# A change to a kernel

A Trainium2 kernel in Tile. Each change is traced through the code before it is run; then its result is given, and at the end why.

## The inputs

From the reference program:

~~~python
D_MODEL = 1024
BATCH = 1
SEQ = 2048
DEPTH = 1
DEC_BATCH = 8
DEC_SEQ = 8
PAST_LEN = 8192
PAGE_SIZE = 128
HEAD_DIM = 64
ATTN_WIDTH = D_MODEL // 2
N_HEADS = ATTN_WIDTH // HEAD_DIM
N_KV_HEADS = N_HEADS // 4
GROUP = N_HEADS // N_KV_HEADS
KV_WIDTH = N_KV_HEADS * HEAD_DIM
WINDOW = 128
BLOCK = WINDOW
POOL_WIDTH = D_MODEL - ATTN_WIDTH
POOL_WINDOWS = (2, 4, 8, 16)
N_POOL_GROUPS = len(POOL_WINDOWS)
POOL_GROUP_WIDTH = POOL_WIDTH // N_POOL_GROUPS
POOL_HIST = max(POOL_WINDOWS) - 1
IN_WIDTH = ATTN_WIDTH + 2 * KV_WIDTH + POOL_WIDTH
N_MEM = 256
N_CROSS_HEADS = 4
CROSS_HEAD_DIM = D_MODEL // N_CROSS_HEADS
D_FF = 4 * D_MODEL
RMS_EPS = 1e-5
NEG_INF = -1e30
kernel_name = 'hymba_swa_sink_pool_memxattn_step'
_drawn_inputs = setup_inputs
def setup_inputs(seed: int = 0) -> dict:
    key = jax.random.key(seed)
    ks = jax.random.split(key, 26)
    f32 = jnp.float32
    def nrm(k, shape, scale=1.0):
        return jax.random.normal(k, shape, f32) * scale
    def gain(k, shape):
        return 1.0 + 0.05 * jax.random.normal(k, shape, f32)
    return {
        'x_prompt': nrm(ks[0], (BATCH, SEQ, D_MODEL)),
        'x_sample': nrm(ks[1], (DEC_BATCH, DEC_SEQ, D_MODEL)),
        'cache_win_k': nrm(ks[2], (DEPTH, DEC_BATCH, WINDOW, N_KV_HEADS, HEAD_DIM)),
        'cache_win_v': nrm(ks[3], (DEPTH, DEC_BATCH, WINDOW, N_KV_HEADS, HEAD_DIM)),
        'state_pool': nrm(ks[4], (DEPTH, DEC_BATCH, POOL_HIST, POOL_WIDTH)),
        'cache_mem_k': nrm(ks[5], (DEPTH, DEC_BATCH, N_MEM, N_CROSS_HEADS, CROSS_HEAD_DIM)),
        'cache_mem_v': nrm(ks[6], (DEPTH, DEC_BATCH, N_MEM, N_CROSS_HEADS, CROSS_HEAD_DIM)),
        'mem_prompt': nrm(ks[7], (BATCH, N_MEM, D_MODEL)),
        'g_mix': gain(ks[8], (DEPTH, D_MODEL)),
        'w_in': nrm(ks[9], (DEPTH, D_MODEL, IN_WIDTH), D_MODEL ** -0.5),
        'attn_sinks': nrm(ks[10], (DEPTH, N_HEADS)),
        'w_pool': nrm(ks[11], (DEPTH, N_POOL_GROUPS, POOL_GROUP_WIDTH, POOL_GROUP_WIDTH), POOL_GROUP_WIDTH ** -0.5),
        'pool_scale': gain(ks[12], (DEPTH, POOL_WIDTH)),
        'w_out': nrm(ks[13], (DEPTH, D_MODEL, D_MODEL), D_MODEL ** -0.5),
        'g_cross': gain(ks[14], (DEPTH, D_MODEL)),
        'g_mem': gain(ks[15], (DEPTH, D_MODEL)),
        'w_cq': nrm(ks[16], (DEPTH, D_MODEL, D_MODEL), D_MODEL ** -0.5),
        'w_ck': nrm(ks[17], (DEPTH, D_MODEL, D_MODEL), D_MODEL ** -0.5),
        'w_cv': nrm(ks[18], (DEPTH, D_MODEL, D_MODEL), D_MODEL ** -0.5),
        'w_co': nrm(ks[19], (DEPTH, D_MODEL, D_MODEL), D_MODEL ** -0.5),
        'g_ffn': gain(ks[20], (DEPTH, D_MODEL)),
        'w_up': nrm(ks[21], (DEPTH, D_MODEL, D_FF), D_MODEL ** -0.5),
        'w_down': nrm(ks[22], (DEPTH, D_FF, D_MODEL), D_FF ** -0.5),
        'g_final': gain(ks[23], (D_MODEL,)),
    }
def setup_inputs(seed=0):
    import zlib
    import numpy as np
    out = dict(_drawn_inputs(seed))
    spreads = {}
    factors = {'g_cross': 8.0}
    for name, (base, spread) in spreads.items():
        noise = np.random.default_rng([zlib.crc32(name.encode()), seed]).standard_normal(out[name].shape)
        drawn = base * np.exp(spread * noise) if base else spread * noise
        out[name] = __import__('jax').numpy.asarray(drawn.astype(out[name].dtype))
    for name, factor in factors.items():
        out[name] = (out[name] * factor).astype(out[name].dtype)
    return out
~~~

## The kernel

This version passes the check below. Parts that the changes do not touch are left out, as marked.

~~~python
from collections import deque
from contextlib import ExitStack
import concourse.bass as bass
import concourse.tile as tile
from concourse import mybir
from concourse.masks import make_identity
from concourse._compat import with_exitstack
F32 = mybir.dt.float32
F32R = mybir.dt.float32r
AF = mybir.ActivationFunctionType
ALU = mybir.AluOpType
P = 128
NB = 384
SEQ = 2048
NTOK = SEQ + 64
EPS = 1e-5
NEG = -1e30
SLOPE = [2.0 ** -(h + 1) for h in range(8)]
POOLW = (2, 4, 8, 16)
SBLOCKS = [
    [(0, 384, 0), (384, 384, 0)],
    [(768, 256, 0), (1024, 256, 64)],
    [(1280, 384, 0), (1664, 384, 0)],
]
V_GMIX, V_GMEM, V_GCROSS, V_GFFN, V_GFINAL = 0, 8, 16, 24, 32
V_PSC, V_SINK, V_SINKS = 40, 44, 52
V_N = 54
C_D, C_DS, C_RC, C_QSC, C_SLS = 0, 256, 640, 704, 708
C_N = 710
class Slots:
    def __init__(self, tiles):
        self.free = deque(tiles)
        self.ids = {id(t) for t in tiles}
    def get(self):
        return self.free.popleft()
    def put(self, *ts):
        for t in ts:
            assert id(t) in self.ids
            self.free.append(t)
@with_exitstack
def kernel_body(ctx: ExitStack, tc: tile.TileContext, io, nW=12, nF=6, nT=8):
    nc = tc.nc
    pool = ctx.enter_context(tc.tile_pool(name="sb", bufs=1))
    psp = ctx.enter_context(tc.tile_pool(name="ps", bufs=1, space=bass.MemoryType.PSUM))
    drp = ctx.enter_context(tc.tile_pool(name="dr", bufs=1, space=bass.MemoryType.DRAM))
    def sb(name, cols, dt=F32):
        return pool.tile([P, cols], dt, name=name, tag=name)
    ACTS = Slots([sb(f"act{i}", 4 * NB, F32R) for i in range(16)])
    WS = Slots([sb(f"w{i}", 1024, F32R) for i in range(nW)])
    FS = Slots([sb(f"f{i}", 1024) for i in range(nF)])
    TS = Slots([sb(f"t{i}", 448) for i in range(nT)])
    XT = [sb("x0", 3136), sb("x1", 3584)]
    MM = Slots([psp.tile([P, 512], F32, name=f"mm{i}", tag=f"mm{i}") for i in range(4)])
    AUX = Slots([psp.tile([P, 512], F32, name=f"aux{i}", tag=f"aux{i}") for i in range(4)])
    wo_s = drp.tile([8, P, 512], F32, name="wo_s", tag="wo_s")
    a_s = drp.tile([2, 4, P, 1024], F32, name="a_s", tag="a_s")
    b_s = drp.tile([8, P, 1024], F32, name="b_s", tag="b_s")
    x_s = drp.tile([P, 8, 64], F32, name="x_s", tag="x_s")
    ident = sb("ident", P)
    make_identity(nc, ident)
    ones = sb("ones", P)
    nc.vector.memset(ones[:], 1.0 / 1024.0)
    eps = sb("eps", 1)
    nc.vector.memset(eps[:], EPS)
    vec = sb("vec", V_N)
    cst = sb("cst", C_N)
    ucar = sb("ucar", 64)
    ucar_v = ucar[:, 0:60].rearrange("p (g t) -> p g t", t=15)
    nc.vector.memset(ucar[:], 0.0)
    kcar = sb("kcar", P)
    RC = [sb(f"rc{i}", 20) for i in range(2)]
    vt = sb("vt", 1024, F32R)
    VS = Slots([vt[:, 256 * i:256 * i + 256] for i in range(4)])
# ... lines 74 to 76 left out
    def f32(ap):
        return ap.bitcast(F32)
    def rnd(ps, hi, lo, scale=None):
        if scale is None:
            nc.scalar.copy(hi, ps)
            nc.vector.tensor_tensor(lo, ps, f32(hi), ALU.subtract)
        else:
            nc.scalar.activation(hi, ps, AF.Copy, scale=scale)
            nc.vector.scalar_tensor_tensor(lo, ps, scale, f32(hi), ALU.mult, ALU.subtract)
    def k4(t, n=NB):
        return t[:, 0:4 * NB].rearrange("p (k n) -> p k n", n=NB)[:, :, 0:n]
    def w8(t):
        return t[:].rearrange("p (k c) -> p k c", c=P)
    def mm3(ps, ks, Wh, Wl, Hh, Hl, first=True, final=True):
        last = len(ks) - 1
        for i, k in enumerate(ks):
            nc.tensor.matmul(ps, Wh(k), Hh(k), start=first and i == 0, stop=False)
            nc.tensor.matmul(ps, Wh(k), Hl(k), start=False, stop=False)
            nc.tensor.matmul(ps, Wl(k), Hh(k), start=False, stop=final and i == last)
    class Stream:
        def __init__(self):
            self.items = deque()
            self.ready = deque()
            self.resW = 0
            self.resF = 0
        def add(self, key, *raw, eng=None):
            self.items.append((key, raw, eng or nc.vector))
        def emit(self):
            key, raw, eng = self.items.popleft()
            th, tl = WS.get(), WS.get()
            r = FS.get()
            w = 1024 // len(raw)
            for i, src in enumerate(raw):
                nc.sync.dma_start(r[:, w * i:w * i + w], src)
            nc.scalar.copy(th[:], r[:, 0:1024])
            eng.tensor_tensor(tl[:], r[:, 0:1024], f32(th[:]), ALU.subtract)
            FS.put(r)
            self.ready.append((key, th, tl))
        def pump(self):
            while self.items and len(WS.free) - 2 >= self.resW and len(self.ready) < 5:
                if len(FS.free) - 1 < self.resF:
                    break
                self.emit()
        def next(self, key):
            if not self.ready:
                self.emit()
            k, th, tl = self.ready.popleft()
            assert k == key, (k, key)
            self.pump()
            return th, tl
    S = Stream()
    CIN = (0, 1, 2, 3, 4, 5, 6, 8, 7, 9)
    FINC, N1W, N1Q = 2, 7, 4
    N1C = ("ck", 4)
    LW = (0, 6, 6)
    for n in ("ck", "cv"):
        for c in range(8):
            S.add((n, c), io["w" + n][c])
    for c in range(8):
        S.add(("cq", c), io["wcqt"][c])
    for c in range(8):
        S.add(("co", c), io["wco"][c])
    for s in range(3):
        for c in CIN:
            S.add(("in", s, c), io["win"][c])
            if s == 0 and c in (0, 1):
                for g in range(2):
                    S.add(("wop", 2 * c + g), io["wop"][2 * c + g])
        for c in range(8):
            S.add(("wo", s, c), io["woa"][c], wo_s[c])
        for hf in range(2):
            for kp in range(4):
                S.add(("A", s, hf, kp), a_s[hf, kp])
        for c in range(8):
            S.add(("B", s, c), b_s[c])
        for g in range(9):
            for c in range(4):
                if g < 8:
                    S.add(("up", s, g, c), io["wup"][4 * g + c])
            for c in range(4):
                if g > 0:
                    S.add(("dn", s, g - 1, c), io["wdn"][4 * (g - 1) + c])
    class Norm:
        def __init__(self, n, x, on_pe=False, add=None):
            self.n, self.x, self.on_pe, self.add = n, x, on_pe, add or nc.vector
            self.acc = None
            self.pm = AUX.get() if on_pe else None
        def sq(self, k, eng=None):
            n = self.n
            if self.on_pe:
                t = TS.get()
                if eng is None:
                    nc.scalar.activation(t[:, 0:n], self.x(k), AF.Square)
                else:
                    eng.tensor_tensor(t[:, 0:n], self.x(k), self.x(k), ALU.mult)
                nc.tensor.matmul(self.pm[:, 0:n], ones[:], t[:, 0:n], start=k == 0, stop=k == 7)
                TS.put(t)
            elif self.acc is None:
                self.acc = TS.get()
                nc.scalar.activation(self.acc[:, 0:n], self.x(k), AF.Square)
            else:
                t = TS.get()
                nc.scalar.activation(t[:, 0:n], self.x(k), AF.Square)
                self.add.tensor_tensor(self.acc[:, 0:n], self.acc[:, 0:n], t[:, 0:n], ALU.add)
                TS.put(t)
        def fin(self):
            n = self.n
            pm = self.pm
            if not self.on_pe:
                pm = AUX.get()
                tc.keep_in_program_order(nc.tensor.matmul(pm[:, 0:n], ones[:], self.acc[:, 0:n], start=True, stop=True))
                TS.put(self.acc)
            y, t = TS.get(), TS.get()
            nc.scalar.activation(t[:, 0:n], pm[:, 0:n], AF.Ln, bias=eps[:])
            nc.scalar.activation(y[:, 0:n], t[:, 0:n], AF.Exp, scale=-0.5)
            nc.vector.scalar_tensor_tensor(t[:, 0:n], y[:, 0:n], -0.5, y[:, 0:n], ALU.mult, ALU.mult)
            nc.vector.scalar_tensor_tensor(t[:, 0:n], pm[:, 0:n], EPS, t[:, 0:n], ALU.add, ALU.mult)
            nc.vector.scalar_tensor_tensor(y[:, 0:n], t[:, 0:n], 1.5, y[:, 0:n], ALU.add, ALU.mult)
            AUX.put(pm)
            TS.put(t)
            self.r = y
# ... lines 198 to 219 left out
        def apply(self, g, hi, lo, piece=8):
            n = self.n
            for k in range(8):
                if k and k % piece == 0:
                    yield
                t = TS.get()
                nc.vector.scalar_tensor_tensor(t[:, 0:n], self.x(k), vec[:, g + k:g + k + 1], self.r[:, 0:n], ALU.mult, ALU.mult)
                nc.scalar.copy(hi(k), t[:, 0:n])
                nc.vector.tensor_tensor(lo(k), t[:, 0:n], f32(hi(k)), ALU.subtract)
                TS.put(t)
            TS.put(self.r)
    def gain(x, hi, lo, gk):
        nc.scalar.activation(hi, x, AF.Copy, scale=gk)
        nc.vector.scalar_tensor_tensor(lo, x, gk, f32(hi), ALU.mult, ALU.subtract)
    class Act:
        def __init__(self, n, nk=8, more=()):
            self.n, self.nk = n, nk
            w, per = (NB, 4) if n <= NB else (512, 3)
            left = 2 * nk - 2 * len(more)
            self.h = [ACTS.get() for _ in range(-(-left // per))]
            self.t = [t[:, w * i:w * i + w] for t in self.h for i in range(per)][:left]
            self.t += [t[:, 512 * i:512 * i + 512] for t in more for i in range(2)]
        def hi(self, k, c0=0, c1=None):
            return self.t[k][:, c0:self.n if c1 is None else c1]
        def lo(self, k, c0=0, c1=None):
            return self.t[self.nk + k][:, c0:self.n if c1 is None else c1]
        def free(self):
            ACTS.put(*self.h)
            self.h = self.t = None
    class Blk:
        pass
    class FB:
        pass
    def order(nch, head, tail, nb):
        out = []
        for lo_, hi_, outer in ((0, head, True), (head, nch - tail, False), (nch - tail, nch, True)):
            if outer:
                out += [(c, b) for b in range(nb) for c in range(lo_, hi_)]
            else:
                out += [(c, b) for c in range(lo_, hi_) for b in range(nb)]
        return out
    def dense(keys, blks, hi, lo, evac, head=2, tail=3, after=None, piece=8, seq=None, early=False):
        nch = len(keys)
        loaded, left, done = {}, {}, {0: 0, 1: 0}
        fetched = 0
        for c, b in seq or order(nch, head, tail, len(blks)):
            while fetched <= c:
                loaded[fetched] = S.next(keys[fetched])
                left[fetched] = len(blks)
                fetched += 1
            th, tl = loaded[c]
            n = blks[b].n
            ps = MM.get()
            for k in range(8):
                nc.tensor.matmul(ps[:, 0:n], w8(th)[:, k, :], hi(b, k), start=k == 0, stop=False)
                nc.tensor.matmul(ps[:, 0:n], w8(th)[:, k, :], lo(b, k), start=False, stop=False)
                nc.tensor.matmul(ps[:, 0:n], w8(tl)[:, k, :], hi(b, k), start=False, stop=k == 7)
                if k < 7 and k % piece == piece - 1:
                    yield
            if early:
                flush()
                early = False
            evac(c, b, ps)
            MM.put(ps)
            left[c] -= 1
            if left[c] == 0:
                WS.put(th, tl)
            flush()
            done[b] += 1
            if after is not None and done[b] == nch:
                later.append([DEF[b], lambda b=b: after(b)])
            yield
    later = []
    RW = 5
    DEF, DEFF = (1, 1), (2, 2)
    PIECE = ((2, 2), (4, 4), (4, 4))
    PIECE0 = 1
    def flush(all_=False):
        for x in list(later):
            x[0] -= 1
            if all_ or x[0] <= 0:
                later.remove(x)
                g = x[1]()
                if g is None:
                    continue
                if all_:
                    run(g)
                elif next(g, 1) is None:
                    later.append([1, lambda g=g: g])
    def run(g):
        for _ in g:
            pass
    def mix(a, b, ra, rb):
        ea = eb = False
        while not (ea and eb):
            for _ in range(ra):
                if next(a, 1) == 1:
                    ea = True
            for _ in range(rb):
                if next(b, 1) == 1:
                    eb = True
    def put_fold(ps, dsts):
        o = FS.get()
        nc.scalar.copy(o[:, 0:512], ps)
        for dst, src in dsts(o):
            nc.sync.dma_start(dst, src)
        FS.put(o)
    def prep_fold():
        wpr = WS.get()
        nc.sync.dma_start(cst[:], io["cst"])
        wp = FS.get()
        nc.sync.dma_start(wp[:, 0:512], io["wpool"])
        for g in range(4):
            c, sc = slice(P * g, P * g + P), vec[:, V_PSC + g:V_PSC + g + 1]
            nc.scalar.activation(wpr[:, c], wp[:, c], AF.Copy, scale=sc)
            nc.vector.scalar_tensor_tensor(wpr[:, 512 + P * g:640 + P * g], wp[:, c], sc, f32(wpr[:, c]), ALU.mult, ALU.subtract)
        FS.put(wp)
        return wpr
    def fold(g, wpr):
        th, tl = S.next(("wop", g))
        for eh in range(2):
            ps = MM.get()
            mm3(ps[:], [0], lambda k: wpr[:, P * g:P * g + P], lambda k: wpr[:, 512 + P * g:512 + P * g + P],
                lambda k: th[:, 512 * eh:512 * eh + 512], lambda k: tl[:, 512 * eh:512 * eh + 512])
            put_fold(ps[:], lambda o: [(wo_s[4 * eh:4 * eh + 4, :, P * g:P * g + P].rearrange("e p c -> p e c"),
                                        o[:, 0:512].rearrange("p (e c) -> p e c", c=P))])
            MM.put(ps)
        WS.put(th, tl)
        if g == 3:
            WS.put(wpr)
    def prologue():
        S.resW, S.resF = 1, 0
        mx = [XT[1][:, 0:1024], XT[1][:, 1024:2048]]
        mem = lambda k: mx[k // 4][:, 256 * (k % 4):256 * (k % 4 + 1)]
        warm = AUX.get()
        for _ in range(14):
            wu = nc.tensor.matmul(warm[:, 0:P], ones[:], ident[:], start=True, stop=True)
        AUX.put(warm)
        nc.sync.dma_start(vec[:], io["vec"])
        nc.sync.dma_start(mx[0][:, 0:512], io["mem"][:, 0:512])
        S.emit()
        hm = Act(256)
        nm = Norm(256, mem, add=nc.vector)
        for i in range(4):
            if i:
                nc.sync.dma_start(mx[i // 2][:, 512 * (i % 2):512 * (i % 2) + 512], io["mem"][:, 512 * i:512 * (i + 1)])
            for k in range(2 * i, 2 * i + 2):
                g = vec[:, V_GMEM + k:V_GMEM + k + 1]
                nc.scalar.activation(hm.hi(k), mem(k), AF.Copy, scale=g)
                nc.vector.scalar_tensor_tensor(hm.lo(k), mem(k), g, f32(hm.hi(k)), ALU.mult, ALU.subtract)
        S.emit()
        for k in range(8):
            nm.sq(k)
        S.pump()
        def evac(a, dst, c, ps):
            t = TS.get()
            nc.vector.tensor_tensor(t[:, 0:256], ps[:, 0:256], nm.r[:, 0:256], ALU.mult)
            MM.put(ps)
            nc.sync.dma_start(dst[:, 256 * c:256 * (c + 1)], t[:, 0:256])
            rnd(t[:, 0:256], a.hi(c), a.lo(c))
            TS.put(t)
        pend, outs = [], []
        for name, dst in (("ck", io["mk"]), ("cv", io["mv"])):
            a = Act(256)
            outs.append(a)
            for c in range(8):
                th, tl = S.next((name, c))
                ps = MM.get()
                with ExitStack() as held:
                    if (name, c) == ("ck", 0):
                        held.enter_context(tc.issue_after(wu.ins))
                    mm3(ps[:, 0:256], range(8), lambda k: w8(th)[:, k, :], lambda k: w8(tl)[:, k, :], hm.hi, hm.lo)
                WS.put(th, tl)
                pend.append((a, dst, c, ps))
                if name == "ck" and c == FINC:
                    nm.fin()
                if name == "cv" or c >= FINC:
                    while pend:
                        evac(*pend.pop(0))
                flush()
                if (name, c) == N1C:
                    norm1(blk[0][0], N1W)
        TS.put(nm.r)
        hm.free()
        mk, mv = outs
        norm1(blk[0][1], N1Q)
        for c in range(8):
            th, tl = S.next(("cq", c))
            for hf in range(2):
                ps = MM.get()
                for h2 in range(2):
                    ks = [(hf * 2 + h2) * 2, (hf * 2 + h2) * 2 + 1]
                    mm3(ps[:, 256 * h2:256 * h2 + 256], ks, lambda k: w8(th)[:, k, :], lambda k: w8(tl)[:, k, :], mk.hi, mk.lo)
                put_fold(ps[:], lambda o: [(a_s[hf, c // 2, :, 512 * (c % 2):512 * (c % 2) + 512], o[:, 0:512])])
                MM.put(ps)
            WS.put(th, tl)
            flush()
        mk.free()
        for h in range(4):
            w = [S.next(("co", 2 * h)), S.next(("co", 2 * h + 1))]
            for mb in range(2):
                for eh in range(2):
                    ps = MM.get()
                    mm3(ps[:], range(2),
                        lambda k: mv.hi(2 * h + k, mb * P, mb * P + P), lambda k: mv.lo(2 * h + k, mb * P, mb * P + P),
                        lambda k: w[k][0][:, 512 * eh:512 * eh + 512], lambda k: w[k][1][:, 512 * eh:512 * eh + 512])
                    kt = h * 2 + mb
                    put_fold(ps[:], lambda o: [(b_s[4 * eh:4 * eh + 4, :, P * kt:P * kt + P].rearrange("e p c -> p e c"),
                                                o[:, 0:512].rearrange("p (e c) -> p e c", c=P))])
                    MM.put(ps)
                flush()
            WS.put(*w[0], *w[1])
        mv.free()
    def make_blks(s):
        blks = []
        off = 0
        for b, (t0, npr, ns) in enumerate(SBLOCKS[s]):
            bl = Blk()
            bl.s, bl.b, bl.t0, bl.np, bl.ns, bl.n, bl.off = s, b, t0, npr, ns, npr + ns, off
            bl.xo = 8 * (t0 + (64 if s == 2 else 0))
            bl.nf = npr + (64 if (s, b) == (2, 1) else 0)
            nx = max(bl.n, bl.nf)
            off += npr
            bl.xv = XT[b][:, 0:8 * nx].rearrange("p (k n) -> p k n", n=nx)
            bl.x = (lambda bl: lambda k, c0=0, c1=None: bl.xv[:, k, c0:bl.n if c1 is None else c1])(bl)
            bl.xf = (lambda bl: lambda k, c0=0, c1=None: bl.xv[:, k, c0:bl.nf if c1 is None else c1])(bl)
            blks.append(bl)
        return blks
    def norm1(bl, wait=2):
        n = bl.n
        if bl.s == 0:
            xs = []
            load_x(bl)
            nm = Norm(n, bl.x)
        else:
            xs = [FS.get() for _ in range(4)]
            for i in range(4):
                nc.sync.dma_start(xs[i][:, 0:2 * n], io["x"][:, bl.xo + 2 * i * n:bl.xo + 2 * (i + 1) * n])
            nm = Norm(n, lambda k: xs[k // 2][:, n * (k % 2):n * (k % 2) + n])
        for k in range(8):
            nm.sq(k)
        def rest():
            nm.fin()
            bl.h1 = Act(n)
            yield from nm.apply(V_GMIX, bl.h1.hi, bl.h1.lo, PIECE0 if bl.s == 0 else PIECE[0][bl.b])
            FS.put(*xs)
        later.append([wait, rest])
    def load_x(bl):
        nc.sync.dma_start(bl.xv[:, :, 0:bl.n], io["x"][:, bl.xo:bl.xo + 8 * bl.n].rearrange("p (k n) -> p k n", n=bl.n))
        if bl.nf > bl.n:
            nc.sync.dma_start(bl.xv[:, :, bl.n:bl.nf], x_s[:])
    def superblock(s, blks, nxt):
        last, has = s == 2, s == 1
# ... lines 473 to 475 left out
        def put_k(src, kv, d):
            r = slice(64 * kv, 64 * kv + 64)
            o = slice(64 - 64 * kv, 128 - 64 * kv)
            rnd(src, kz[kv][0][r, d], kz[kv][1][r, d])
            nc.scalar.copy(kz[kv][0][o, d], src)
            nc.vector.tensor_tensor(kz[kv][1][o, d], src, f32(kz[kv][0][r, d]), ALU.subtract)
# ... lines 482 to 559 left out
        DSC = (1,)
        late = []
        def tick(all_=False):
            for x in list(late):
                x[0] -= 1
                if x[0] <= 0 or all_:
                    late.remove(x)
                    x[1]()
        def pool_mix(g, bl):
# ... lines 569 to 571 left out
            L = n + w - 1
# ... lines 573 to 584 left out
        def pool_fin(g, bl, src, prev):
# ... lines 586 to 596 left out
            if bl.ns:
                src = us[:, g, :, 16 - w:23]
                L = 8 + w - 1
# ... lines 600 to 621 left out
        def make_v(so):
            pv = AUX.get()
            nc.tensor.transpose(pv[:, 0:P], v32[:, so:so + P], ident[:])
            v = VS.get()
            src = pv[:, 0:P].rearrange("p (a d) -> p a d", d=64)
            hi = v[:, 0:256].rearrange("p (a x) -> p a x", x=64)[:, 0:4:3, :]
            lo = v[:, 64:192].rearrange("p (a x) -> p a x", x=64)
            rnd(src, hi, lo)
            AUX.put(pv)
            return v
# ... lines 632 to 661 left out
        def attn_exp(u):
            t, k0 = u.st, u.t.k0
            for j in range(4):
                e = u.Lv[:, j, k0:256]
                nc.scalar.activation(e, e, AF.Exp, bias=t[:, 4 + j:5 + j], accum_out=t[:, 8 + j:9 + j])
            nc.scalar.activation(t[:, 12:16], t[:, 12:16], AF.Exp)
        def attn_nrm(u):
            t, k0 = u.st, u.t.k0
            nc.vector.tensor_tensor(t[:, 12:16], t[:, 12:16], t[:, 8:12], ALU.add)
            nc.vector.reciprocal(t[:, 16:20], t[:, 12:16])
            for j in range(4):
                e = u.Lv[:, j, k0:256]
                eng = nc.vector if j in DSC else nc.gpsimd
                eng.tensor_scalar(e, e, t[:, 16 + j:17 + j], 1.0, ALU.mult, ALU.mult)
            st.put(t)
# ... lines 677 to 712 left out
        def attn_sample():
            bl = smp
            LS = FS.get()
# ... lines 716 to 766 left out
            for bg in range(2):
                o = po[:, P * bg:P * bg + P]
                for kv in range(2):
                    nc.tensor.matmul(o, vS[0:64, kv, :], pts[2 * kv + bg][0:64, P:256], start=kv == 0, stop=False)
                ov = o.rearrange("p (j b t) -> p j b t", j=4, t=8)
                for kv in range(2):
                    pv = pts[2 * kv + bg][:, 0:P].rearrange("p (j b t) -> p j b t", j=4, t=8)
                    for b in range(4):
                        nc.tensor.matmul(ov[:, :, b, :], cvz[bg][:, b, kv, :], pv[:, :, b, :], start=False, stop=kv == 1 and b == 3)
            TS.put(*pts)
            d = slice(bl.np, bl.np + 64)
            src = po[:, 0:256].rearrange("p (g j n) -> p j g n", g=2, j=4)
            for j in range(4):
                hi = k4(bl.q[0])[:, j, d].rearrange("p (g n) -> p g n", n=32)
                lo = k4(bl.q[1])[:, j, d].rearrange("p (g n) -> p g n", n=32)
                rnd(src[:, j], hi, lo)
            AUX.put(po)
            TS.put(smt)
            FS.put(*cvs)
            yield
        S.resW, S.resF = LW[s], 1
        hi1 = lambda b, k: blks[b].h1.hi(k)
        lo1 = lambda b, k: blks[b].h1.lo(k)
        if has:
            lead = [(0, 0), (1, 0), (2, 0), (0, 1), (1, 1), (2, 1), (3, 1), (4, 1), (5, 1)]
            rest = [(3, 0), (4, 0), (5, 0)]
        else:
            lead = [(0, 0), (1, 0), (2, 0), (0, 1), (1, 1), (3, 0), (4, 0), (5, 0)]
            rest = [(2, 1), (3, 1), (4, 1), (5, 1)]
        if s == 0:
            lead[:5] = [(0, 0), (0, 1), (1, 0), (1, 1), (2, 0)]
        qdone = set()
        def evac_in(c, b, ps):
            in_evac(CIN[c], b, ps)
            qdone.add((c, b))
        ug = dense([("in", s, c) for c in CIN], blks, hi1, lo1, evac_in, piece=2,
                   seq=lead + rest + [(c, b) for c in range(6, 10) for b in (0, 1)])
        if s == 0:
            wpr = prep_fold()
        while len(qdone) < len(lead):
            m = len(qdone)
            while len(qdone) == m:
                next(ug)
            if s == 0 and m < 4:
                fold(m, wpr)
        S.resW = RW
        def attn():
            nonlocal vprev_
            units = []
            for bl in blks:
                for c0 in range(0, bl.np, P):
                    tl = Tile_()
                    tl.bl, tl.c0 = bl, c0
                    tl.k0 = P if bl.t0 + c0 == 0 else 0
                    for kv in range(2):
                        u = Tile_()
                        u.t, u.kv = tl, kv
                        units.append(u)
            if has:
                yield from attn_sample()
                while not qdone >= set(rest):
                    yield
            stages = (attn_a, attn_exp, attn_nrm, attn_t, attn_pv)
            for i in range(len(units) + max(LAGS)):
                for x in ORDER:
                    if x < 0:
                        yield
                    elif 0 <= i - LAGS[x] < len(units):
                        u = units[i - LAGS[x]]
                        while x == 0 and u.t.bl.b == 1 and not qdone >= set(rest):
                            yield
                        stages[x](u)
                tick()
        LAGS, ORDER, RA, RB = (0, 0, 1, 2, 3), (0, 1, -1, 2, 3, -1, 4, -1), 1, 1
# ... lines 841 to 844 left out
        mix(attn(), ug, RA, RB)
        tick(True)
        vcarry[0] = vprev_
        for bl in blks:
            bl.h1.free()
        if last:
            VS.put(vprev_)
        for kv in range(2):
            WS.put(*kz[kv])
        FS.put(v32)
        S.resW, S.resF = 0, 1
        for bl in blks:
            load_x(bl)
        def add_evac(c, b, ps):
            bl = blks[b]
            nc.vector.tensor_tensor(bl.x(c), ps[:, 0:bl.n], bl.x(c), ALU.add)
            gain(bl.x(c), bl.h2.hi(c), bl.h2.lo(c), vec[:, V_GCROSS + c:V_GCROSS + c + 1])
            bl.norm.sq(c)
        def mix_hi(hl):
            return lambda b, k: k4(blks[b].q[hl] if k < 4 else blks[b].d[hl], blks[b].n)[:, k % 4, :]
        def after_out(b):
            bl = blks[b]
            ACTS.put(*bl.q, *bl.d)
            bl.rc = RC[b]
            bl.norm.fin_cols(bl.rc)
        for bl in blks:
            bl.norm = Norm(bl.n, bl.x)
            bl.h2 = Act(bl.n)
        run(dense([("wo", s, c) for c in range(8)], blks, mix_hi(0), mix_hi(1), add_evac, head=3, tail=2, after=after_out))
        for bl in blks:
            bl.pt = [[None, None], [None, None]]
        def cross():
            pend = None
            def cross_b(u):
                bl, c0, hf, Pt = u
                ps = AUX.get()
                for i in range(4):
                    nc.tensor.transpose(ps[:, P * i:P * i + P], Pt[:, P * i:P * i + P], ident[:])
                FS_or.put(Pt)
                d = slice(c0, c0 + P)
                rnd(ps[:].rearrange("p (i n) -> p i n", n=P), k4(bl.pt[hf][0])[:, :, d], k4(bl.pt[hf][1])[:, :, d])
                AUX.put(ps)
            FS_or = cp
            for hf in range(2):
                A = [S.next(("A", s, hf, kp)) for kp in range(4)]
                for bl in blks:
                    bl.pt[hf] = [ACTS.get(), ACTS.get()]
                    for c0 in range(0, bl.np, P):
                        ps = MM.get()
                        mm3(ps[:], range(8), lambda k: bl.h2.hi(k, c0, c0 + P), lambda k: bl.h2.lo(k, c0, c0 + P),
                            lambda k: A[k // 2][0][:, 512 * (k % 2):512 * (k % 2) + 512], lambda k: A[k // 2][1][:, 512 * (k % 2):512 * (k % 2) + 512])
                        t = st.get()
                        Pt = FS_or.get()
                        psv = ps[:].rearrange("p (h m) -> p h m", m=256)
                        nc.vector.tensor_reduce(t[:, 0:2], psv, mybir.AxisListType.X, ALU.max)
                        i = c0 // P
                        nc.vector.tensor_scalar(t[:, 2:4], t[:, 0:2], bl.rc[:, 4 + i:5 + i], None, ALU.mult)
                        for h in range(2):
                            nc.scalar.activation(Pt[:, 256 * h:256 * h + 256], psv[:, h, :], AF.Exp, bias=t[:, 2 + h:3 + h], scale=bl.rc[:, i:i + 1], accum_out=t[:, 4 + h:5 + h])
                        nc.vector.reciprocal(t[:, 6:8], t[:, 4:6])
                        for h in range(2):
                            nc.gpsimd.tensor_scalar(Pt[:, 256 * h:256 * h + 256], Pt[:, 256 * h:256 * h + 256], t[:, 6 + h:7 + h], 1.0, ALU.mult, ALU.mult)
                        MM.put(ps)
                        st.put(t)
                        flush()
                        if pend is not None:
                            cross_b(pend)
                        pend = (bl, c0, hf, Pt)
                        yield
                    if hf == 1:
                        bl.h2.free()
                for a in A:
                    WS.put(*a)
            cross_b(pend)
            yield
        def load_split(src):
            r, th, tl = FS.get(), ACTS.get(), ACTS.get()
            nc.sync.dma_start(r[:, 0:1024], src)
            nc.scalar.copy(th[:, 0:1024], r[:, 0:1024])
            nc.vector.tensor_tensor(tl[:, 0:1024], r[:, 0:1024], f32(th[:, 0:1024]), ALU.subtract)
            FS.put(r)
            return th, tl
# ... lines 927 to 1050 left out
        def add_evac2(c, b, ps):
            bl = blks[b]
            nc.vector.tensor_tensor(bl.x(c, 0, bl.np), ps[:, 0:bl.np], bl.x(c, 0, bl.np), ALU.add)
            for p in bl.parts:
                gain(p.x(c), p.fb.h3.hi(c, p.o, p.o + p.n), p.fb.h3.lo(c, p.o, p.o + p.n), vec[:, V_GFFN + c:V_GFFN + c + 1])
            bl.norm.sq(c)
        def after_co(b):
            bl = blks[b]
            for hf in range(2):
                ACTS.put(*bl.pt[hf])
            bl.norm.fin()
            bl.r3 = bl.norm.r
# ... lines 1063 to 1093 left out
        def up_evac(g):
            def f(c, b, ps):
# ... lines 1096 to 1098 left out
                H = hid[(g, b)]
# ... lines 1100 to 1109 left out
        def up(g):
            run(dense([("up", s, g, c) for c in range(4)], fbs,
                      lambda b, k: fbs[b].h3.hi(k), lambda b, k: fbs[b].h3.lo(k), up_evac(g),
                      head=2 if g == 0 else 0, tail=0, early=s > 0 and g == 0))
        def down(g):
# ... lines 1115 to 1118 left out
            if fin:
                for fb in fbs:
                    for p in fb.parts:
                        p.norm = Norm(p.n, p.x, on_pe=last and fb is fbs[1])
            for mp, b in seq:
                if mp not in loaded:
                    loaded[mp] = S.next(("dn", s, g, mp))
                    left[mp] = nb
                th, tl = loaded[mp]
                fb = fbs[b]
                n = fb.n
                H = hid[(g, b)]
                for m2 in range(2):
                    m = 2 * mp + m2
                    ps = MM.get()
                    mm3(ps[:, 0:n], range(4), lambda k: w8(th)[:, 4 * m2 + k, :], lambda k: w8(tl)[:, 4 * m2 + k, :], H.hi, H.lo)
                    for p in fb.parts:
                        nc.vector.tensor_tensor(p.x(m), ps[:, p.o:p.o + p.n], p.x(m), ALU.add)
                        if fin:
                            p.norm.sq(m)
                    MM.put(ps)
                left[mp] -= 1
                if left[mp] == 0:
                    WS.put(th, tl)
                flush()
                if fin and mp == 3:
                    for i, p in enumerate(fb.parts):
                        later.append([DEFF[b] + i, lambda p=p: final(p)])
            for b in range(nb):
                hid.pop((g, b)).free()
        def final(p):
            p.norm.fin()
            n, yo = p.n, 8 * (p.bl.t0 + p.c0)
            for k in range(8):
                nc.vector.scalar_tensor_tensor(p.x(k), p.x(k), vec[:, V_GFINAL + k:V_GFINAL + k + 1], p.norm.r[:, 0:n], ALU.mult, ALU.mult)
                if k % 2 == 1:
                    nc.sync.dma_start(io["y"][:, yo + (k - 1) * n:yo + (k + 1) * n].rearrange("p (k n) -> p k n", n=n), p.bl.xv[:, k - 1:k + 1, p.c0:p.c0 + n])
                    if has and k < 7:
                        yield
            TS.put(p.norm.r)
        S.resF = 0
        up(0)
        for g in range(1, 8):
            if has and g == 7:
                S.resF = 4
                norm1(nxt[0], 1)
            up(g)
            if g < 7:
                down(g - 1)
        for fb in fbs:
            fb.h3.free()
        for bl in blks:
            TS.put(bl.r3)
        S.resF = 4 if nxt is not None else 0
        if nxt is not None:
            norm1(nxt[1 if has else 0])
        down(6)
        if nxt is not None and not has:
            norm1(nxt[1])
        if has:
            S.resW = 4
        down(7)
    TS2 = [sb(f"cp{i}", 512) for i in range(2)]
    vcarry = [None]
    blk = [make_blks(s) for s in range(3)]
    prologue()
    for s in range(3):
        superblock(s, blk[s], blk[s + 1] if s < 2 else None)
    flush(True)
_OUTS = [
    ("y", (P, 8 * NTOK)), ("wkp", (P, P)), ("wvp", (P, P)), ("poolp", (P, 60)), ("mk", (P, 2048)), ("mv", (P, 2048)),
    ("wks", (P, 8, P)), ("wvs", (8, P, P)), ("pools", (P, 480)),
]
def _layout(inp):
    import numpy as np
    A = {k: np.asarray(v) for k, v in inp.items()}
    def cols(w):
        k = w.shape[0] // P
        return np.ascontiguousarray(w.reshape(k, P, -1, P).transpose(2, 1, 0, 3).reshape(-1, P, k * P))
    def rows(w):
        return np.ascontiguousarray(w.reshape(-1, P, w.shape[1]))
    arr = {}
    xt = np.concatenate([A["x_prompt"][0], A["x_sample"].reshape(64, 1024)], 0)
    parts = []
    for sbk in SBLOCKS:
        for t0, npr, ns in sbk:
            xb = np.concatenate([xt[t0:t0 + npr], xt[SEQ:SEQ + ns]], 0)
            parts.append(xb.T.reshape(8, P, -1).transpose(1, 0, 2).reshape(P, -1))
    arr["x"] = np.ascontiguousarray(np.concatenate(parts, 1))
    arr["mem"] = np.ascontiguousarray(A["mem_prompt"][0].T.reshape(8, P, 256).transpose(1, 0, 2).reshape(P, -1))
    hp = [h for j in range(4) for h in (j, 4 + j)]
    perm = np.concatenate([np.arange(64 * h, 64 * h + 64) for h in hp])
    order = np.concatenate([np.arange(512, 768), perm, np.arange(768, 1280)])
    arr["win"] = cols(A["w_in"][0][:, order])
    wo = A["w_out"][0]
    arr["woa"] = cols(wo[perm])
    arr["wop"] = rows(wo[512:])
    arr["wpool"] = np.ascontiguousarray(A["w_pool"][0].transpose(2, 0, 1).reshape(P, 512))
    arr["wck"] = cols(A["w_ck"][0])
    arr["wcv"] = cols(A["w_cv"][0])
    arr["wcqt"] = cols(np.ascontiguousarray(A["w_cq"][0].T))
    arr["wcq"] = rows(A["w_cq"][0])
    arr["wco"] = rows(A["w_co"][0])
    arr["wup"] = cols(A["w_up"][0])
    wd = A["w_down"][0].reshape(8, 4, P, 4, 2, P).transpose(0, 3, 2, 4, 1, 5)
    arr["wdn"] = np.ascontiguousarray(wd.reshape(32, P, 1024))
    ck = A["cache_win_k"][0]
    cv = A["cache_win_v"][0]
# ... lines 1227 to 1272 left out
def kernel(**inputs):
# ... lines 1274 to 1278 left out
    io, feed = {}, {}
    for name, a in arr.items():
        feed[f"in_{name}"] = a
        io[name] = nc.dram_tensor(f"in_{name}", a.shape, F32, kind="ExternalInput").ap()
    for name, shape in _OUTS:
        io[name] = nc.dram_tensor(f"out_{name}", shape, F32, kind="ExternalOutput").ap()
# ... lines 1285 to 1290 left out
        for t0, npr, _ in sbk:
# ... lines 1292 to 1306 left out
~~~

## The check

Each version is built for the chip and then run in the instruction-level simulator with its race detector on. The run must end, and the outputs must be finite and agree with the reference within bounds. A version can fail by a data race, a semaphore race, a deadlock, NaN or inf, wrong values, a read of memory that it has not written, or a refusal by the build. The simulator fills memory that was never written with NaN and refuses most reads of bytes that still belong to an earlier tile. Tile gives a tile its slot at its first write; tiles of one tag take their slots in the order in which the code first writes them, while other ready work may be reordered; a deadlock over slots is found when the kernel is built.

## Change 1, to the kernel above

~~~diff
--- before.py
+++ after.py
@@ -55,6 +55,7 @@
     wo_s = drp.tile([8, P, 512], F32, name="wo_s", tag="wo_s")
     a_s = drp.tile([2, 4, P, 1024], F32, name="a_s", tag="a_s")
     b_s = drp.tile([8, P, 1024], F32, name="b_s", tag="b_s")
+    m_s = drp.tile([2, P, 2048], F32, name="m_s", tag="m_s")
     x_s = drp.tile([P, 8, 64], F32, name="x_s", tag="x_s")
     ident = sb("ident", P)
     make_identity(nc, ident)
@@ -126,24 +127,48 @@
             return th, tl
     S = Stream()
     CIN = (0, 1, 2, 3, 4, 5, 6, 8, 7, 9)
-    FINC, N1W, N1Q = 2, 7, 4
-    N1C = ("ck", 4)
+    FINC = 2
+    FOLDS = [[("A", i // 4, i % 4)] for i in range(8)] + [[("B", h, 0), ("B", h, 1)] for h in range(4)]
+    def order(nch, head, tail, nb):
+        out = []
+        for lo_, hi_, outer in ((0, head, True), (head, nch - tail, False), (nch - tail, nch, True)):
+            if outer:
+                out += [(c, b) for b in range(nb) for c in range(lo_, hi_)]
+            else:
+                out += [(c, b) for c in range(lo_, hi_) for b in range(nb)]
+        return out
+    def add_folds(i):
+        for kind, x, y in FOLDS[i] if i < len(FOLDS) else ():
+            if kind == "A":
+                if y == 0:
+                    S.add(("mk", x), m_s[0][:, 1024 * x:1024 * x + 1024])
+                S.add(("cq", x, y), *[io["wcqt"][2 * y + j][:, 512 * x:512 * x + 512] for j in range(2)])
+            elif y == 0:
+                if x % 2 == 0:
+                    S.add(("mv", x // 2), m_s[1][:, 512 * x:512 * x + 1024])
+                for k in range(2):
+                    S.add(("co", 2 * x + k), io["wco"][2 * x + k])
     LW = (0, 6, 6)
     for n in ("ck", "cv"):
         for c in range(8):
             S.add((n, c), io["w" + n][c])
-    for c in range(8):
-        S.add(("cq", c), io["wcqt"][c])
-    for c in range(8):
-        S.add(("co", c), io["wco"][c])
     for s in range(3):
         for c in CIN:
-            S.add(("in", s, c), io["win"][c])
-            if s == 0 and c in (0, 1):
+            if s == 0 and c < 2:
                 for g in range(2):
                     S.add(("wop", 2 * c + g), io["wop"][2 * c + g])
-        for c in range(8):
-            S.add(("wo", s, c), io["woa"][c], wo_s[c])
+            S.add(("in", s, c), io["win"][c])
+        if s == 0:
+            add_folds(0)
+            seen = set()
+            for i, (c, b) in enumerate(order(8, 2, 2, 2)):
+                if c not in seen:
+                    S.add(("wo", s, c), io["woa"][c], wo_s[c])
+                    seen.add(c)
+                add_folds(i + 1)
+        else:
+            for c in range(8):
+                S.add(("wo", s, c), io["woa"][c], wo_s[c])
         for hf in range(2):
             for kp in range(4):
                 S.add(("A", s, hf, kp), a_s[hf, kp])
@@ -250,14 +275,6 @@
         pass
     class FB:
         pass
-    def order(nch, head, tail, nb):
-        out = []
-        for lo_, hi_, outer in ((0, head, True), (head, nch - tail, False), (nch - tail, nch, True)):
-            if outer:
-                out += [(c, b) for b in range(nb) for c in range(lo_, hi_)]
-            else:
-                out += [(c, b) for c in range(lo_, hi_) for b in range(nb)]
-        return out
     def dense(keys, blks, hi, lo, evac, head=2, tail=3, after=None, piece=8, seq=None, early=False):
         nch = len(keys)
         loaded, left, done = {}, {}, {0: 0, 1: 0}
@@ -293,7 +310,7 @@
     RW = 5
     DEF, DEFF = (1, 1), (2, 2)
     PIECE = ((2, 2), (4, 4), (4, 4))
-    PIECE0 = 1
+    PIECE0 = 2
     def flush(all_=False):
         for x in list(later):
             x[0] -= 1
@@ -371,17 +388,14 @@
         for k in range(8):
             nm.sq(k)
         S.pump()
-        def evac(a, dst, c, ps):
+        def evac(dst, c, ps):
             t = TS.get()
             nc.vector.tensor_tensor(t[:, 0:256], ps[:, 0:256], nm.r[:, 0:256], ALU.mult)
             MM.put(ps)
             nc.sync.dma_start(dst[:, 256 * c:256 * (c + 1)], t[:, 0:256])
-            rnd(t[:, 0:256], a.hi(c), a.lo(c))
             TS.put(t)
-        pend, outs = [], []
-        for name, dst in (("ck", io["mk"]), ("cv", io["mv"])):
-            a = Act(256)
-            outs.append(a)
+        pend = []
+        for i, name in enumerate(("ck", "cv")):
             for c in range(8):
                 th, tl = S.next((name, c))
                 ps = MM.get()
@@ -390,46 +404,67 @@
                         held.enter_context(tc.issue_after(wu.ins))
                     mm3(ps[:, 0:256], range(8), lambda k: w8(th)[:, k, :], lambda k: w8(tl)[:, k, :], hm.hi, hm.lo)
                 WS.put(th, tl)
-                pend.append((a, dst, c, ps))
+                pend.append((m_s[i], c, ps))
                 if name == "ck" and c == FINC:
                     nm.fin()
                 if name == "cv" or c >= FINC:
                     while pend:
                         evac(*pend.pop(0))
                 flush()
-                if (name, c) == N1C:
-                    norm1(blk[0][0], N1W)
+                if (name, c) == ("ck", 3):
+                    norm1(blk[0][0], 4)
+                if (name, c) == ("cv", 0):
+                    norm1(blk[0][1], 4)
+                if (name, c) == ("cv", 3):
+                    wpr = prep_fold()
+                    S.resW = 4
         TS.put(nm.r)
         hm.free()
-        mk, mv = outs
-        norm1(blk[0][1], N1Q)
-        for c in range(8):
-            th, tl = S.next(("cq", c))
-            for hf in range(2):
+        for g in range(2):
+            fold(g, wpr)
+        return wpr
+    held_m = {}
+    def fold_step(kind, x, y):
+        if kind == "A":
+            if y == 0:
+                held_m["k"] = S.next(("mk", x))
+            mh, ml = held_m["k"]
+            th, tl = S.next(("cq", x, y))
+            for c2 in range(2):
                 ps = MM.get()
                 for h2 in range(2):
-                    ks = [(hf * 2 + h2) * 2, (hf * 2 + h2) * 2 + 1]
-                    mm3(ps[:, 256 * h2:256 * h2 + 256], ks, lambda k: w8(th)[:, k, :], lambda k: w8(tl)[:, k, :], mk.hi, mk.lo)
-                put_fold(ps[:], lambda o: [(a_s[hf, c // 2, :, 512 * (c % 2):512 * (c % 2) + 512], o[:, 0:512])])
+                    mm3(ps[:, 256 * h2:256 * h2 + 256], (2 * h2, 2 * h2 + 1),
+                        lambda k: th[:, 512 * c2 + P * k:512 * c2 + P * k + P], lambda k: tl[:, 512 * c2 + P * k:512 * c2 + P * k + P],
+                        lambda k: mh[:, 256 * k:256 * k + 256], lambda k: ml[:, 256 * k:256 * k + 256])
+                put_fold(ps[:], lambda o: [(a_s[x, y, :, 512 * c2:512 * c2 + 512], o[:, 0:512])])
                 MM.put(ps)
             WS.put(th, tl)
-            flush()
-        mk.free()
-        for h in range(4):
-            w = [S.next(("co", 2 * h)), S.next(("co", 2 * h + 1))]
-            for mb in range(2):
-                for eh in range(2):
-                    ps = MM.get()
-                    mm3(ps[:], range(2),
-                        lambda k: mv.hi(2 * h + k, mb * P, mb * P + P), lambda k: mv.lo(2 * h + k, mb * P, mb * P + P),
-                        lambda k: w[k][0][:, 512 * eh:512 * eh + 512], lambda k: w[k][1][:, 512 * eh:512 * eh + 512])
-                    kt = h * 2 + mb
-                    put_fold(ps[:], lambda o: [(b_s[4 * eh:4 * eh + 4, :, P * kt:P * kt + P].rearrange("e p c -> p e c"),
-                                                o[:, 0:512].rearrange("p (e c) -> p e c", c=P))])
-                    MM.put(ps)
-                flush()
+            if y == 3:
+                WS.put(mh, ml)
+            return
+        if y == 0:
+            if x % 2 == 0:
+                held_m["v"] = S.next(("mv", x // 2))
+            held_m["w"] = [S.next(("co", 2 * x)), S.next(("co", 2 * x + 1))]
+        mh, ml = held_m["v"]
+        w = held_m["w"]
+        o_ = 512 * (x % 2) + P * y
+        for eh in range(2):
+            ps = MM.get()
+            mm3(ps[:], range(2),
+                lambda k: mh[:, o_ + 256 * k:o_ + 256 * k + P], lambda k: ml[:, o_ + 256 * k:o_ + 256 * k + P],
+                lambda k: w[k][0][:, 512 * eh:512 * eh + 512], lambda k: w[k][1][:, 512 * eh:512 * eh + 512])
+            kt = x * 2 + y
+            put_fold(ps[:], lambda o: [(b_s[4 * eh:4 * eh + 4, :, P * kt:P * kt + P].rearrange("e p c -> p e c"),
+                                        o[:, 0:512].rearrange("p (e c) -> p e c", c=P))])
+            MM.put(ps)
+        if y == 1:
             WS.put(*w[0], *w[1])
-        mv.free()
+            if x % 2 == 1:
+                WS.put(mh, ml)
+    def fold_at(i):
+        for f in FOLDS[i] if i < len(FOLDS) else ():
+            fold_step(*f)
     def make_blks(s):
         blks = []
         off = 0
@@ -801,14 +836,12 @@
             qdone.add((c, b))
         ug = dense([("in", s, c) for c in CIN], blks, hi1, lo1, evac_in, piece=2,
                    seq=lead + rest + [(c, b) for c in range(6, 10) for b in (0, 1)])
-        if s == 0:
-            wpr = prep_fold()
         while len(qdone) < len(lead):
             m = len(qdone)
             while len(qdone) == m:
                 next(ug)
-            if s == 0 and m < 4:
-                fold(m, wpr)
+            if s == 0 and m < 2:
+                fold(m + 2, wpr)
         S.resW = RW
         def attn():
             nonlocal vprev_
@@ -870,7 +903,11 @@
         for bl in blks:
             bl.norm = Norm(bl.n, bl.x)
             bl.h2 = Act(bl.n)
-        run(dense([("wo", s, c) for c in range(8)], blks, mix_hi(0), mix_hi(1), add_evac, head=3, tail=2, after=after_out))
+        if s == 0:
+            fold_at(0)
+        for i, _ in enumerate(dense([("wo", s, c) for c in range(8)], blks, mix_hi(0), mix_hi(1), add_evac, head=3 if s else 2, tail=2, after=after_out)):
+            if s == 0:
+                fold_at(i + 1)
         for bl in blks:
             bl.pt = [[None, None], [None, None]]
         def cross():
@@ -1158,6 +1195,9 @@
             TS.put(p.norm.r)
         S.resF = 0
         up(0)
+        if s == 0:
+            nc.sync.dma_start(io["mk"], m_s[0])
+            nc.sync.dma_start(io["mv"], m_s[1])
         for g in range(1, 8):
             if has and g == 7:
                 S.resF = 4
@@ -1181,7 +1221,7 @@
     TS2 = [sb(f"cp{i}", 512) for i in range(2)]
     vcarry = [None]
     blk = [make_blks(s) for s in range(3)]
-    prologue()
+    wpr = prologue()
     for s in range(3):
         superblock(s, blk[s], blk[s + 1] if s < 2 else None)
     flush(True)
~~~

### Trace

1. The hunks, in order.
 - A DRAM tile `m_s` [2, 128, 2048] is added.
 - `order` moves up, `FOLDS` and `add_folds` appear, and the stream order changes: `wop` goes before `in`, and `mk`, `cq`, `mv`, `co` are interleaved with `wo` for s = 0.
 - `PIECE0` goes from 1 to 2.
 - The prologue's `evac` stores to `m_s` and no longer splits into `Act` tiles. `norm1` calls move to ck 3 and cv 0. `prep_fold` moves to cv 3 with `S.resW = 4`, then two `fold` calls follow.
 - `fold_step` and `fold_at` replace the cq and co loops.
 - The superblock folds only g = 2, 3.
 - The `wo` loop runs `fold_at`, with head 2 when s = 0.
 - Two DRAM-to-DRAM copies write `io["mk"]` and `io["mv"]` after `up(0)`.
 - `wpr = prologue()` is bound in `kernel_body`.

2. Does the consuming order match the stream for `wop`? The stream has wop0, wop1, in0, wop2, wop3, in1, in2 and so on. The prologue takes wop0 and wop1. The lead list for s = 0 begins (0,0), (0,1), (1,0). Item (0,0) takes in0, and `next(ug)` returns at the yield that follows its `evac`, so nothing more is fetched; `fold(2)` then takes wop2. Item (0,1) fetches nothing; `fold(3)` takes wop3. Item (1,0) takes in1. The assertion `k == key` holds.

3. Does it match in the `wo` phase? `order(8, 2, 2, 2)` gives (0,0), (1,0), (0,1), (1,1), (2,0), (2,1), …, (5,1), (6,0), (7,0), (6,1), (7,1). The stream puts `add_folds(0)` first, then for index i a new `wo` at its first use, then `add_folds(i + 1)`. `dense` gets head 2, tail 2 and piece 8. Since `k < 7 and k % 8 == 7` never holds, it yields once per item, and `fold_at(i + 1)` follows. Within a step, `fold_step` takes mk before cq, and mv before co 2x and co 2x+1, as added. Orders agree through fold 11 after i = 10; indices 12 to 16 are empty in both.

4. Can `WS` run empty (default of 12)? Entering cv 3 with `resW` 1, four items are ready (8 slots); after the put 4 are free and `wpr` leaves 3. With `resW` 4: cv 4 pops with no emission, free 5 after its put; cv 5 leaves 7; cv 6 emits one and returns to 7 free, 2 ready; cv 7 the same. Sum: 1 + 4 + 7 = 12. The two folds keep that state. The superblock's `kz` takes four, as its `WS.put(*kz[kv])` loop shows, leaving 3. in0 emits wop3, free 1. `fold(2)` ends at 3, in0's release gives 5, and `fold(3)` emits two (free 1), then returns its pair and `wpr`, free 4. At (5,0), in2 to in5 hold 8 and `kz` 4: exactly 12, with no get pending. Lines 473 to 475, where `kz` is set up, are left out; that count rests on the puts.

5. `WS` in the `wo` phase: held at most are wo0, wo1, mk and cq (8) in the A part, and mv 2, co 4, wo 2 (8) in the B part. Outside `pump`, which checks `WS.free` first, `S.next` emits only when `ready` is empty, and then at most 6 are held, so two are free. mk is returned at y = 3 and mv at x odd, y = 1, each before the next is taken. No exhaustion.

6. Is `m_s` read before it is written? Writers are the sixteen `evac` DMAs, all in the prologue: `pend` is drained at every c ≥ 2 of ck and every c of cv. The mk item stands behind all ten `in` items, and `pump` holds at most five ready, so mk0 is emitted well inside superblock 0; mv later. All writes precede in program order, and Tile tracks accesses to the tile, so the read waits on them. The final copies after `up(0)` also read written bytes; both operands are DRAM and 128 by 2048. Closed.

7. Are `a_s`, `b_s` and `wo_s` written before the stream prefetches them? `wo_s` is complete at `fold(3)`, before in1 is even taken. `a_s` is finished by fold 7, after i = 6. A(0,0) can be emitted at the earliest when co6 is popped in fold 11, with co7, wo6, wo7 ahead. B comes after eight A items, all consumed after fold 11. Closed.

8. Fold indices. A, old: columns 128·k of wcqt[c] with k = 4hf + 2h2 + {0, 1}. New: slice 512x of wcqt[2y + j] sits at 512·c2, local k = 2h2 + {0, 1}. The mk slice 1024x holds chunks 4x to 4x+3, read at 256·k. Output `a_s[x, y, :, 512 * c2]` equals the old one with c = 2y + c2. B, h = 3, mb = 1: old column 256·(6 + k) + 128; new: slice base 1024 plus 512 + 128 + 256k, the same. Values hold. The two 256-column groups of a bank run one after the other, so the second `start` clears bits of a completed group only, which per the Trainium skill on PSUM leaves its data alone.

9. Is `h1` finished before `ug` reads it? Block 0: queued after ck 3's flush with 4, fires at ck 7; pieces of two end at cv 2. Block 1: queued after cv 0, fires at cv 4, and ends at cv 7, before the superblock. Just in time, but complete.

10. `load_x` of block 1 at cv 0 overwrites XT[1], which holds `mem`. Every read of `mem` (the `hm` splits and `nm.sq`) is issued earlier, and `evac` reads only `ps` and `nm.r`; Tile orders the overwrite after those readers.

11. Other pools. ACTS: `hm` 4 + 8 for two `h1` = 12 of 16. TS: `nm.r`, two accumulators or `r`, and temporaries stay under 8. MM: three pending at ck 2, as before. `put_fold` and `emit` return FS at once.

12. Names: `wpr` in the superblock is now read from `kernel_body`, bound before the loop; `prep_fold` reads `vec`, loaded at the prologue's start. `cst` loads earlier than before.

13. Weighing: no fault was found. The riskiest new access is the stream's read of `m_s`; the queue position behind the ten `in` items and the prologue's drained `pend` close it. The unseen superblock lines leave a small doubt. A pass is forecast.

Verdict before the run: it passes the check (chance of passing: 88 in 100).

### Result

The version passed the check. It also gave the right result on a Trainium2 chip.

## Why change 1 passed

A near version read memory that it had not written, or went out of bounds:

~~~text
RuntimeError: Attempt to read data for sbuf tensor act8_71 (id: 14) accessed memory that's uninitialized
~~~

From that version to this one:

~~~diff
--- before.py
+++ after.py
@@ -311,5 +311,5 @@
     DEF, DEFF = (1, 1), (2, 2)
     PIECE = ((2, 2), (4, 4), (4, 4))
-    PIECE0 = 1
+    PIECE0 = 2
     def flush(all_=False):
         for x in list(later):
@@ -413,7 +413,7 @@
                 flush()
                 if (name, c) == ("ck", 3):
-                    norm1(blk[0][0], 3)
-                if (name, c) == ("cv", 1):
-                    norm1(blk[0][1], 5)
+                    norm1(blk[0][0], 4)
+                if (name, c) == ("cv", 0):
+                    norm1(blk[0][1], 4)
                 if (name, c) == ("cv", 3):
                     wpr = prep_fold()
~~~

The weak point is the deferred `norm1` of block 1: one `flush()` runs one piece, and `fold` never flushes, so block 1's `h1` must be finished by the flush after `ug` item (0, 0), the only one between cv 7 and its first reader. With `PIECE0 = 2`, `apply` makes four pieces. `norm1(blk[0][1], 4)`, queued after cv 0's flush, fires at cv 4 and ends at cv 7; block 0 runs from ck 7 to cv 2.

The near version had `PIECE0 = 1`, hence eight pieces, and `norm1(blk[0][1], 5)` after cv 1. That fires at cv 6, so only k = 0 and 1 are written when the prologue ends. The flush after `ug` item (0, 0) adds k = 2, and then item (0, 1) reads every k of block 1.

`hm` holds act0 to act3 and block 0's `h1` act4 to act7, so block 1's starts at act8, whose fourth quarter is `hi(3)`. The uninitialized read of `act8_71` is very likely that operand; the message names the tensor, not the instruction.

The rule comes from the code: `later` orders writes only by how many flushes run, and Tile cannot order a read after a write that has not yet been issued. The message shows the simulator refusing that read.

The trace in hindsight. The forecast was right. Step 9 decided it: both blocks' pieces recount correctly, but its "Just in time" is slightly too strict: the flush after `ug` item (0, 0) was still to spare, while the near version came five pieces short even with it. Step 7 is false in "at the earliest when co6 is popped in fold 11": at that pop `wo` 5, the `mv` pair and co6 hold six `WS` tiles and co7, `wo` 6 and `wo` 7 the other six, so ("A", 0, 0, 0) is emitted no sooner than the pop of `wo` 6. Its conclusion stands, since `a_s` is complete by fold 7. In step 5, six held tiles leave six free, more than the two needed. Step 4's totals of 12 recount, though `kz` rested on left-out lines; the clean run settles that doubt and the step 13 one.

To carry over. When work is deferred by a flush countdown and cut into pieces, count the flushes between queueing and the first reader, including helpers that do not flush. Recount whenever the wait, the piece size or the place of the call moves.
